# A change to a kernel

A Trainium2 kernel in Tile. Each change is traced through the code before it is run; then its result is given, and at the end why.

## The inputs

From the reference program:

~~~python
D_MODEL = 1024
BATCH = 1
SEQ = 1024
DEPTH = 2
GRID_W = 64
CTX_LEN = 256
EPS = 1e-6
F_GROUPS = 4
F_GROUP_DIM = D_MODEL // 16
F_WIDTH = F_GROUPS * F_GROUP_DIM
M_HEADS = 4
M_HEAD_DIM = 3 * D_MODEL // 32
M_WIDTH = M_HEADS * M_HEAD_DIM
M_CHUNK = 64
K_CONV = 5
A_HEADS = 4
A_NOPE = 64
A_ROPE = 32
A_V = 3 * D_MODEL // 32
A_WIDTH = A_HEADS * A_V
Q_LORA = D_MODEL // 4
KV_LORA = D_MODEL // 8
Q_BLOCK = 128
ROPE_THETA = 10000.0
MLP_HIDDEN = 4 * D_MODEL
IN_WIDTHS = (F_WIDTH, M_WIDTH, M_WIDTH, M_WIDTH, M_WIDTH, 4 * M_HEADS, Q_LORA, KV_LORA, A_ROPE)
IN_WIDTH = F_WIDTH + 4 * M_WIDTH + 4 * M_HEADS + Q_LORA + KV_LORA + A_ROPE
MIX_WIDTH = F_WIDTH + M_WIDTH + A_WIDTH
kernel_name = "hybrid_fourier_mlstm_mla_dit_block"
_drawn_inputs = setup_inputs
def setup_inputs(seed: int = 0) -> dict:
    key = jax.random.key(seed)
    ks = jax.random.split(key, 24)
    nrm = lambda k, shape, s: jax.random.normal(k, shape, jnp.float32) * s
    gain = lambda k, shape: 1.0 + 0.02 * jax.random.normal(k, shape, jnp.float32)
    f_bias = jnp.linspace(3.0, 6.0, M_HEADS, dtype=jnp.float32)
    z = jnp.zeros((M_HEADS,), jnp.float32)
    gate_base = jnp.concatenate([z, f_bias, z, f_bias])
    return {
        "x": nrm(ks[0], (BATCH, SEQ, D_MODEL), 1.0),
        "c": nrm(ks[1], (BATCH, D_MODEL), 1.0),
        "ctx": nrm(ks[2], (BATCH, CTX_LEN, D_MODEL), 1.0),
        "c_ctx": nrm(ks[3], (D_MODEL,), 1.0),
        "w_mod": nrm(ks[4], (DEPTH, D_MODEL, 6 * D_MODEL), 0.5 * D_MODEL ** -0.5),
        "b_mod": nrm(ks[5], (DEPTH, 6 * D_MODEL), 0.01),
        "g_norm1": gain(ks[6], (DEPTH, D_MODEL)),
        "g_norm2": gain(ks[7], (DEPTH, D_MODEL)),
        "w_in": nrm(ks[8], (DEPTH, D_MODEL, IN_WIDTH), D_MODEL ** -0.5),
        "b_gates": gate_base[None, :] + nrm(ks[9], (DEPTH, 4 * M_HEADS), 0.1),
        "conv_qk": nrm(ks[10], (DEPTH, K_CONV, 2 * M_WIDTH), K_CONV ** -0.5),
        "g_mlstm": gain(ks[11], (DEPTH, M_WIDTH)),
        "g_q_norm": gain(ks[12], (DEPTH, Q_LORA)),
        "g_kv_norm": gain(ks[13], (DEPTH, KV_LORA)),
        "w_uq": nrm(ks[14], (DEPTH, Q_LORA, A_HEADS * (A_NOPE + A_ROPE)), Q_LORA ** -0.5),
        "w_ukv": nrm(ks[15], (DEPTH, KV_LORA, A_HEADS * (A_NOPE + A_V)), KV_LORA ** -0.5),
        "w_out": nrm(ks[16], (DEPTH, MIX_WIDTH, D_MODEL), MIX_WIDTH ** -0.5),
        "w_up": nrm(ks[17], (DEPTH, D_MODEL, MLP_HIDDEN), D_MODEL ** -0.5),
        "w_down": nrm(ks[18], (DEPTH, MLP_HIDDEN, D_MODEL), MLP_HIDDEN ** -0.5),
        "g_final": gain(ks[19], (D_MODEL,)),
    }
def setup_inputs(seed=0):
    import zlib
    import numpy as np
    out = dict(_drawn_inputs(seed))
    spreads = {}
    factors = {'ctx': 3.681,
     'g_norm1': 8.0,
     'g_norm2': 4.488,
     'g_mlstm': 8.0,
     'g_q_norm': 8.0,
     'g_kv_norm': 8.0,
     'g_final': 2.858}
    for name, (base, spread) in spreads.items():
        noise = np.random.default_rng([zlib.crc32(name.encode()), seed]).standard_normal(out[name].shape)
        drawn = base * np.exp(spread * noise) if base else spread * noise
        out[name] = __import__('jax').numpy.asarray(drawn.astype(out[name].dtype))
    for name, factor in factors.items():
        out[name] = (out[name] * factor).astype(out[name].dtype)
    return out
~~~

## The kernel

This version passes the check below. Parts that the changes do not touch are left out, as marked.

~~~python
import concourse.bass as bass
import concourse.tile as tile
from concourse import mybir
F32 = mybir.dt.float32
F32R = mybir.dt.float32r
I32 = mybir.dt.int32
AF = mybir.ActivationFunctionType
ALU = mybir.AluOpType
AX = mybir.AxisListType
PSUM = bass.MemoryType.PSUM
D = 1024
NL = 1024
NCX = 256
NT = NL + NCX
EPS = 1e-6
HID = 4096
BLK = [(0, 512, 0), (512, 512, 0), (1024, 256, 1)]
V_C, V_BM, V_G1, V_G2, V_GF, V_CV, V_GM, V_GQ, V_GK, V_BG = 0, 16, 112, 128, 144, 152, 212, 218, 222, 224
NV = 226
C_ID, C_CC, C_SS, C_MK, C_AR, C_RP, C_AC = 0, 128, 256, 384, 640, 1152, 2176
# ... lines 21 to 26 stand in the diff
    def nm(s):
        uid[0] += 1
        return f"{s}_{uid[0]}"
    seen, alias = {}, {}
    def T(pool, shape, dt=F32, tag=None, **kw):
        if tag in alias:
            tag, kw = alias[tag], {}
            if isinstance(tag, tuple):
                pool, tag = tag
        assert kw == seen.setdefault((id(pool), tag), kw) or not kw, tag
        kw = seen[(id(pool), tag)]
        return pool.tile(list(shape), dt, tag=tag, name=nm(tag), **kw)
    keep = []
    class Pools:
        def __init__(self):
            self.l = []
        def __call__(self, name, bufs=1, side="left", space=None):
            kw = dict(name=nm(name), bufs=bufs, reuse_waits="tile")
            if space is not None:
                kw["space"] = space
            else:
                kw["side"] = side
            cm = tc.tile_pool(**kw)
            p = cm.__enter__()
            keep.append(p)
            self.l.append(cm)
            return p
        def close(self):
            for cm in reversed(self.l):
                cm.__exit__(None, None, None)
            self.l = []
    V, S, G, PE = nc.vector, nc.scalar, nc.gpsimd, nc.tensor
    def f32(ap):
        return ap.bitcast(F32)
    dram = Pools()
    dp = dram("dram", space=bass.MemoryType.DRAM)
    def DT(name, shape):
        return T(dp, shape, F32, tag=name)
    cpool = Pools()
    cst = cpool("const")
    ident = T(cst, [128, 128], tag="cst")
    nc.sync.dma_start(ident, A["cst"][:, :128])
    vec = T(cst, [128, NV], tag="vec")
    nc.sync.dma_start(vec, A["vec"])
    ones = T(cst, [128, 128], tag="ones")
    V.memset(ones, 1.0)
    modT = [T(cst, [128, 2, 48], tag=f"mod{l}") for l in range(2)]
# ... lines 74 to 80 stand in the diff
    V.memset(kcol[:, 1:2], 2.282174203884313)
    def mm3(ps, lh, ll, rh, rl, first, last):
        PE.matmul(ps, lh, rh, start=first, stop=False)
        PE.matmul(ps, lh, rl, start=False, stop=False)
        PE.matmul(ps, ll, rh, start=False, stop=last)
    def split(dst, src, hi=None, lo=None):
        (hi or S).activation(dst[0], src, AF.Copy) if (hi is None or hi is S) else hi.tensor_copy(dst[0], src)
        (lo or G).tensor_tensor(dst[1], src, f32(dst[0]), ALU.subtract)
    ring = None
    NRING = 10
    wcnt = [0, 9]
    def wunit(src):
        f = T(ring, [128, 512], tag="wf", bufs=3)
        nc.sync.dma_start(f, src)
        r = T(ring, [128, 2, 512], F32R, tag="wr", bufs=NRING)
        wcnt[0] += 1
        split((r[:, 0], r[:, 1]), f, lo=V if wcnt[0] < wcnt[1] and wcnt[0] % 2 else G)
        return r
    def rstd_small(y, v, n, pool, rows=128):
        hv = T(pool, [128, 16], tag="rs_h")[:rows, :n]
        V.tensor_scalar(hv, v, -0.5, None, ALU.mult)
        V.tensor_scalar(y.bitcast(I32), v.bitcast(I32), -0.5, 1597463007.0, ALU.mult, ALU.add)
        t = T(pool, [128, 16], tag="rs_t")[:rows, :n]
        for _ in range(3):
# ... lines 105 to 116 stand in the diff
        rstd_small(y[:, :nt], v[:, :nt], nt, pool)
        dg = T(pool, [128, 512], tag="rb_d")
        pb = T(psp, [128, 512], tag=tag)
        for t in range(nt):
            sl = slice(t * 128, (t + 1) * 128)
            V.tensor_scalar(dg[:, sl], ident, y[:, t:t + 1], None, ALU.mult)
            PE.matmul(pb[:, sl], ones, dg[:, sl], start=True, stop=True)
        return pb
    xs = [DT(f"xs{b}", [128, 8, BLK[b][1]]) for b in range(3)]
    dq = DT("dq", [384, NT])
    dk = DT("dk", [384, NT])
    dv = DT("dv", [NT, 768])
    du = DT("du", [256, NT])
    dg_ = DT("dgt", [16, NT])
# ... lines 131 to 136 left out
    dW = DT("dW", [104, 128])
    dy = DT("dy", [1024, NT])
    dC = DT("dC", [2, 10, 96, 388])
    dsm = DT("dsm", [4, 3, 512])
    drc = DT("drc", [4, 3, 512])
# ... lines 142 to 148 stand in the diff
                yield
        sb = T(pool, [4, 512], tag="gvs")
        V.tensor_copy(sb, ps[:4, :])
        p2 = T(psp[1], [128, 512], tag=tags[1])
        for i in range(4):
            PE.matmul(p2[:, 2 * i:2 * i + 2], sb[:, i * 128:(i + 1) * 128], sel, start=True, stop=True)
        V.tensor_tensor(
            modT[l][:, :, c * 4:(c + 1) * 4],
            p2[:, 0:8].rearrange("p (j w) -> p w j", w=2),
            vec[:, V_BM + 48 * l + 4 * c:V_BM + 48 * l + 4 * c + 4].unsqueeze(1).to_broadcast([128, 2, 4]),
            ALU.add)
        if c == 3:
            make_G(l, 0)
# ... lines 162 to 167 stand in the diff
    def pull(g, n):
        for _ in range(n):
            try:
                next(g)
            except StopIteration:
                return False
        return True
    def make_G(l, i):
        for w in range(2):
# ... lines 177 to 189 stand in the diff
        for k in range(8):
            t = T(pool, [128, 512], tag="md_t")[:, :n]
            V.scalar_tensor_tensor(t, xt[:, k, :], Gm[l][i][:, w, k:k + 1], R[:, :n], ALU.mult, ALU.mult)
            sh = modT[l][:, w, 24 * i + k:24 * i + k + 1]
            if k % 2 == 0:
                S.activation(h[:, 0, k, :], t, AF.Identity, bias=sh)
                V.scalar_tensor_tensor(h[:, 1, k, :], t, sh, f32(h[:, 0, k, :]), ALU.add, ALU.subtract)
            else:
                S.activation(t, t, AF.Identity, bias=sh)
                split((h[:, 0, k, :], h[:, 1, k, :]), t)
    big = {}
    def open_ring(sd):
        nonlocal ring
        ring = Pools()
        rp = ring("ring", side=sd)
        closer, ring = ring, rp
        return closer
    def open_big(sd, b):
        p = Pools()
        big[b] = p("big", side=sd)
        return p
    def h_tile(b):
        return T(big[b], [128, 2, 8, BLK[b][1]], F32R, tag=f"A{b}")
    side = "right"
    other = "left"
    rings = [open_big(side, 0), open_big(side, 2), open_ring(side), open_big(side, 1)]
    hT = [h_tile(b) for b in range(3)]
    def open_ip(sd):
        p = Pools()
# ... lines 219 to 226 stand in the diff
    xp = st("xp", side=other)
    xT = [T(xp, [128, 8, BLK[b][1]], tag=f"x{b}") for b in range(3)]
    ss = [T(xp, [128, BLK[b][1]], tag=f"ss{b}") for b in range(3)]
    wk = st("startup", side=other)
    seen[(id(wk), "sm")] = dict(bufs=3)
    seen[(id(wk), "gw")] = dict(bufs=6)
    alias["md_t"] = alias["rb_d"] = "sm"
    alias["sq"] = "gw"
    def in_psum():
        p = Pools()
        return p, p("psm", bufs=4, space=PSUM), p("pst", bufs=2, space=PSUM), p("psg", bufs=2, space=PSUM)
    ipp, psm, pst, psg = in_psum()
    gt = T(wk, [128, 16], tag="sm")
# ... lines 240 to 247 stand in the diff
        if b:
            S.copy(xT[b][:, :, 0:1], modT[0][:, 0, 0:8].unsqueeze(2))
        for q in range(4):
            nc.sync.dma_start(xT[b][:, 2 * q:2 * q + 2], A["x"][:, 2 * q:2 * q + 2, t0:t0 + n])
        for k in range(8):
            if k:
                sq = T(wk, [128, 512], tag="sq")
            dst = sq if k else ss[b]
            S.activation(dst[:, :n], xT[b][:, k], AF.Square)
            if k:
                V.tensor_tensor(ss[b][:, :n], ss[b][:, :n], sq[:, :n], ALU.add)
        if b == 0:
            R = rstd_bcast(ss[b], n, D, wk, pst, "t")
# ... lines 261 to 278 left out
    gv = gemv([(0, c) for c in range(4)], ipwk, (psg, pst), ("gv", "t"), load=wunit0)
# ... lines 280 to 292 left out
    for l in range(2):
        last = l == 1
        ctx_all = not last
        ap_ = Pools()
        if l:
            side, other = other, side
            ip, ipwk = open_ip(side)
        wk = ipwk
        prep = ap_("prep", side=other)
        krw = T(prep, [128, NT], tag="krw")
        ckn = T(prep, [128, 2, NT], F32R, tag="ckn")
        cqn = T(prep, [128, 2, 2, NT], F32R, tag="cqn")
        aT = T(prep, [128, 104], tag="aT")
        wkT = T(prep, [128, 104], tag="wkT")
        flT = T(prep, [128, 104], tag="flT")
        decb = T(prep, [96, 80], tag="decb")
        wq = T(prep, [128, 2, 1024], F32R, tag="wq")
# ... lines 310 to 319 stand in the diff
            for k in range(8):
                w_ = r[k // 2]
                mm3(ps[:, :n], w_[:, 0, k % 2, sl], w_[:, 1, k % 2, sl], hT[b][:, 0, k, :], hT[b][:, 1, k, :], k == 0, k == 7)
            return ps
        todo = [6, 0, 1, 5, 4, 3, 7, 8]
        ahead = [unit(l, 2) if l else unit0]
        def fetch():
# ... lines 327 to 334 stand in the diff
        cv = Pools()
        cvp = cv("cv", side=other)
# ... lines 337 to 343 stand in the diff
            if len(tiles) > 1:
                pair = T(cvp, [128, 1286], tag=("rb", "ac")[nlow // 2 % 2])
            for j in range(len(tiles)):
                ps = fm(r, tiles[j], b)
                o = pair[:, 512 * j:512 * j + 512] if len(tiles) > 1 else T(wk, [128, 512], tag="ev")
                S.copy(o[:, :n], ps[:, :n])
                raw.append(o)
                accum_ss(s2, o[:, :n], j, wk, n)
            R = rstd_bcast(s2, n, 128 * len(tiles), wk, pst, "t")
            for j, o in enumerate(raw):
                V.scalar_tensor_tensor(o[:, :n], o[:, :n], g[:, j:j + 1], R[:, :n], ALU.mult, ALU.mult)
                split((dst[:, 0, j, t0:t0 + n], dst[:, 1, j, t0:t0 + n]), o[:, :n], lo=V)
# ... lines 356 to 362 stand in the diff
                    mm3(ps[:, :256], hT[b][:, 0, k, sl], hT[b][:, 1, k, sl], r[k // 2][:, 0, k % 2, :], r[k // 2][:, 1, k % 2, :], k == 0, k == 7)
                rows = slice(t0 + t * 128, t0 + (t + 1) * 128)
                nv = (256, 128, 0)[u]
                o = T(wk, [128, 256], tag="vo")
                if nv:
                    S.copy(o[:, :nv], ps[:, :nv])
                if nv < 256:
                    S.activation(o[:, nv:], ps[:, nv:256], AF.Tanh, scale=0.5)
                nc.sync.dma_start(dv[rows, u * 256:(u + 1) * 256], o)
        r = unit_()
        r1 = unit_(False)
        for b in range(3):
            t0, n, w = BLK[b]
            if b < 2 or ctx_all:
                for i in range(2):
                    ps = fm(r, i, b)
                    o = T(wk, [128, 512], tag="ev")
                    S.copy(o[:, :n], ps[:, :n])
# ... lines 381 to 386 stand in the diff
            t0, n, w = BLK[b]
            ps = fm(r, 0, b)
            gst = T(wk, [16, 512], tag="gst")
            S.activation(gst[:, :n], ps[:16, :n], AF.Identity, bias=vec[:16, V_BG + l:V_BG + l + 1])
            nc.sync.dma_start(dg_[:, t0:t0 + n], gst[:, :n])
            S.copy(krw[64:128, t0:t0 + n], ps[64:128, :n])
            lownorm(r, (1,), b, vec[:, V_GK + l:V_GK + l + 1], ckn.unsqueeze(2))
            if b < 2 or ctx_all:
                lownorm(r1, (0, 1), b, vec[:, V_GQ + 2 * l:V_GQ + 2 * l + 2], cqn)
        fetch()
        gpp = Pools()
        gp = gpp("gp", side=other)
# ... lines 399 to 407 left out
        S.activation(ab, ab, AF.Exp, scale=-1.0)
# ... lines 409 to 465 left out
        nc.sync.dma_start(decb, ddc.partition_broadcast(96) if False else ddc.to_broadcast([96, 80]))
# ... lines 467 to 469 left out
        S.activation(wi, cm, AF.Exp, bias=mc[:, 0:1], scale=-1.0)
        nc.sync.dma_start(dW, wi)
        wkr = T(gp, [104, 128], tag="lf")
        S.activation(wkr, a_, AF.Exp, bias=mc[:, 1:2])
        V.tensor_tensor(cm, cm, bt, ALU.add)
        S.activation(cm, cm, AF.Exp, bias=kcol[:104, 1:2], scale=-1.0)
        for w_, src, n0 in ((wq, A["w_uq"][l], 1024), (wkv, A["w_ukv"][l], 640)):
            for c0 in range(0, n0, 512):
                c1 = min(n0, c0 + 512)
                f = T(ring, [128, 512], tag="wf", bufs=3)
# ... lines 480 to 486 stand in the diff
                    for src, dst in ((a_, aT), (wkr, wkT), (cm, flT)):
                        ps = T(pst, [128, 512], tag="t")
                        PE.transpose(ps[:, :104], src, ident[:104, :104])
# ... lines 490 to 521 stand in the diff
            v_tiles(r, 1, b)
# ... lines 523 to 528 stand in the diff
        ipp.close()
        alias.clear()
        for p_ in reversed(rings):
            p_.close()
        border = (0, 2, 1) if ctx_all else (0, 1)
        blocks = [(h, qb) for h in range(4) for qb in border]
        nb = len(border)
        xpp0 = Pools()
        xp0 = xpp0("x0", side=side)
        mx = Pools()
# ... lines 539 to 547 stand in the diff
            return slice(ci * 128, (ci + 1) * 128)
        def fourier(fo):
            tb = T(fo, [128, 4, 2, 2, 256], F32R, tag="tb")
            for i in range(4):
                nc.gpsimd.dma_start(tb[:, i], A["dft"][:, i])
            cc = T(fo, [128, 2, 128], tag="cc")
            nc.sync.dma_start(cc, A["cst"][:, C_CC:C_CC + 256].rearrange("p (d t) -> p d t", d=2))
            acol = T(fo, [128, 2], F32R, tag="acol")
            nc.gpsimd.dma_start(acol, A["cst"][:, C_AC:C_AC + 2])
            ar = tb[0:1, 3, 0, 0, :]
            nn = NT if ctx_all else NL
            CC, SS = cc[:, 0], cc[:, 1]
            for i in range(2):
                sl = slice(i * 128, (i + 1) * 128)
# ... lines 562 to 565 left out
                for (o, N, scl) in ((0, NL, 1.0), (NL, NCX, 2.0))[:2 if ctx_all else 1]:
# ... lines 567 to 604 left out
                    for q in range(2):
                        pa = T(psL, [128, 512], tag="l")
                        for e in ((1, 0) if lat else (0,)):
                            nt = 2 if lat else 1
# ... lines 609 to 620 left out
                    pa, pb = pp
# ... lines 622 to 633 left out
                    pc = T(psL, [128, 512], tag="l")
                    nt = 2 if lat else 1
# ... lines 636 to 643 left out
        def mlstm(mlp_):
# ... lines 645 to 654 left out
            for p in range(9):
                for d in range(2):
# ... lines 657 to 666 left out
                    wv = T(mlp_, [128, 4, 128], tag="Mb", bufs=2)
                    G.tensor_tensor(wv[:, :, :97], vc, wcol.unsqueeze(2).to_broadcast([128, 4, 97]), ALU.mult)
                    pc = T(psL, [128, 512], tag="l")
# ... lines 670 to 758 left out
        scale = 96.0 ** -0.5
        rope = T(kp, [128, NL], tag="rope")
        nc.sync.dma_start(rope[64:128], A["cst"][64:128, C_RP:C_RP + NL])
        KT = [T(xp0, [128, 4096], F32R, tag="x0")[:97, :2 * NT].rearrange("p (l t) -> p l t", l=2), T(kp, [97, 2, NT], F32R, tag="KT")]
        Vt = [T(atp, [128, 2, 2, 2, 97], F32R, tag=f"Vt{i}") for i in range(5)]
        Qs, Pr = {}, {}
        def k_rope():
# ... lines 766 to 771 left out
            for b in range(3):
                t0, n, w = BLK[b]
# ... lines 774 to 791 left out
        def k_piece(h, b):
            t0, n, w = BLK[b]
# ... lines 794 to 797 left out
            K = KT[h % 2]
            split((K[0:64, 0, tt], K[0:64, 1, tt]), ps[:64, :n], lo=V)
        def q_piece(h, b):
            t0, n, w = BLK[b]
            tt = slice(t0, t0 + n)
            Q = T(kp, [97, 2, 512], F32R, tag="Q", bufs=3)
            ps = T(psM, [128, 512], tag="m")
            for k in range(2):
                cols = slice(512 * k + 128 * h, 512 * k + 128 * h + 128)
                mm3(ps[:, :n], wq[:, 0, cols], wq[:, 1, cols], cqn[:, 0, k, tt], cqn[:, 1, k, tt], k == 0, k == 1)
            qf = T(kp, [96, 512], tag="qf")
            if w == 0:
                S.copy(qf[:64, :n], ps[:64, :n])
                q1 = T(kp, [96, 512], tag="q1")
                V.tensor_tensor(qf[64:96, :n], ps[64:96, :n], rope[64:96, tt], ALU.mult)
                V.tensor_tensor(q1[64:96, :n], ps[96:128, :n], rope[96:128, tt], ALU.mult)
                V.tensor_tensor(qf[64:96, :n], qf[64:96, :n], q1[64:96, :n], ALU.add)
            else:
# ... lines 816 to 844 stand in the diff
            nqt = nq // 128
            ya = T(atp, [97, 512], tag="ya", bufs=2)
            S.copy(ya[:, :nq], po[:97, :nq])
            nc.sync.dma_start(dsm[h, qb:qb + 1, :nq], ya[96:97, :nq])
            rc = T(atp, [128, 4], tag="rc", bufs=2)
            nc.sync.dma_start(rc[:, :nqt], dsm[h, qb, :nq].rearrange("(c p) -> p c", p=128))
            V.reciprocal(rc[:, :nqt], rc[:, :nqt])
            nc.sync.dma_start(drc[h, qb, :nq].rearrange("(c p) -> p c", p=128), rc[:, :nqt])
            Rb = T(atp, [96, 512], tag="Rb", bufs=2)
            nc.sync.dma_start(Rb[:, :nq], drc[h, qb:qb + 1, :nq].to_broadcast([96, nq]))
            G.tensor_tensor(ya[:96, :nq], ya[:96, :nq], Rb[:, :nq], ALU.mult)
            nc.sync.dma_start(dy[640 + 96 * h:736 + 96 * h, tt], ya[:96, :nq])
        xT, ss, yT, wo = [None] * 3, [None] * 3, [None] * 3, []
# ... lines 858 to 863 left out
        def load_y(b):
            t0, n, w = BLK[b]
            yT[b] = h_tile(b)
            for k in range(8):
                yf = T(wk, [128, 512], tag=("yf", "yf2")[k % 2])
                nc.sync.dma_start(yf[:, :n], dy[k * 128:(k + 1) * 128, t0:t0 + n])
                split((yT[b][:, 0, k], yT[b][:, 1, k]), yf[:, :n], lo=V)
        def out_tile(j, b):
            t0, n, w = BLK[b]
            r = wo[j]
            xo = T(wk, [128, 512], tag="xo", bufs=2)
            nc.sync.dma_start(xo[:, :n], xs[b][:, j] if l else A["x"][:, j, t0:t0 + n])
            ps = T(psm, [128, 512], tag="mm")
            for k in range(8):
                mm3(ps[:, :n], r[k // 4][:, 0, k % 4], r[k // 4][:, 1, k % 4], yT[b][:, 0, k], yT[b][:, 1, k], k == 0, k == 7)
            V.scalar_tensor_tensor(xT[b][:, j], ps[:, :n], modT[l][:, w, 16 + j:17 + j], xo[:, :n], ALU.mult, ALU.add)
            accum_ss(ss[b], xT[b][:, j], j, wk, n)
# ... lines 881 to 890 left out
        tot = sum(steps[:-1])
        def side_work():
            nonlocal fq, mlq
            if mlq is not None:
                quota["m"] += quota["rm"]
                while quota["m"] >= 1:
                    quota["m"] -= 1
                    if not pull(gm_, 1):
                        mlq.close()
                        mlq = None
                        fq = Pools()
                        quota["g"] = fourier(fq("fo", side=other))
                        break
            elif quota["g"] is not None:
                quota["f"] += quota["rf"]
                while quota["f"] >= 1:
                    quota["f"] -= 1
                    if not pull(quota["g"], 1):
                        quota["g"] = None
# ... lines 910 to 916 stand in the diff
            bg = []
            if qb == 0:
                for b in border[1:]:
                    bg += prepare(h, b)
            elif qb == 1 and h < 3:
                bg = [lambda b=b: k_piece(h + 1, b) for b in range(3)] + prepare(h + 1, 0)
            lastb = bi == len(blocks) - 1
            if lastb:
                while mlq is not None or quota["g"] is not None:
# ... lines 926 to 931 left out
                wk = atp
                pm0 = Pools()
                psm = pm0("psm0", bufs=2, space=PSUM)
                x_tiles(xp0, (0,))
            Q, K = Qs[h, qb], KT[h % 2]
            po = T(psV, [128, 512], tag="v")
            nbg = len(bg)
            for i, kt in enumerate(kts):
# ... lines 940 to 942 left out
                S.activation(pf[:, :nq], ps[:, :nq], AF.Exp, scale=scale)
                PT = T(atp, [128, 2, 512], F32R, tag="PT", bufs=5)
                split((PT[:, 0, :nq], PT[:, 1, :nq]), pf[:, :nq], lo=(V, G, G)[kt % 3])
                v = Vt[kt // 2]
                mm3(po[:97, :nq], v[:, 0, kt % 2, h % 2], v[:, 1, kt % 2, h % 2], PT[:, 0, :nq], PT[:, 1, :nq], i == 0, i == len(kts) - 1)
                if h == 1 and qb == 1 and kt % 2:
# ... lines 949 to 952 left out
                    side_work()
                elif i == 0:
                    wo.append(wtile(A["w_out"][l, 0]))
                    for b in border[:-1]:
# ... lines 957 to 965 stand in the diff
        rings.append(open_big(other, 1))
# ... lines 967 to 996 stand in the diff
        NG = HID // 256
        ss = [T(xp if b else xp0, [128, BLK[b][1]], tag=f"ss{b}") for b in range(nb)]
        def up_block(wu, b):
            n = BLK[b][1]
            res = []
            for g in range(2):
                ps = T(psu, [128, 512], tag="u")
                for k in range(8):
                    mm3(ps[:, :n], wu[g][k // 4][:, 0, k % 4], wu[g][k // 4][:, 1, k % 4], h2[b][:, 0, k], h2[b][:, 1, k], k == 0, k == 7)
                rr = T(wk, [128, 512], tag="rr", bufs=2)
                S.activation(rr[:, :n], ps[:, :n], AF.Relu)
                V.scalar_tensor_tensor(rr[:, :n], ps[:, :n], 0.0, rr[:, :n], ALU.max, ALU.mult)
                a = T(wk, [128, 2, 512], F32R, tag="a", bufs=6)
# ... lines 1010 to 1016 stand in the diff
            for j in range(8):
                ps = T(psd, [128, 512], tag="d")
                sl = slice(j % 4 * 128, (j % 4 + 1) * 128)
                for i in range(2):
                    wd_ = wd[i][j // 4]
                    mm3(ps[:, :n], wd_[:, 0, sl], wd_[:, 1, sl], a[i][:, 0, cs_], a[i][:, 1, cs_], i == 0, i == 1)
# ... lines 1023 to 1041 stand in the diff
                    late.pop()()
                late.append(lambda: mod_next(b))
        late = []
        def mod_next(b):
# ... lines 1046 to 1061 stand in the diff
        pull(gv, 1000)
        last_down(*pend)
        if late:
            late.pop()()
        mp.close()
        alias.clear()
        xpp.close()
        xpp0.close()
    for p_ in reversed(rings):
        p_.close()
    cpool.close()
    dram.close()
def host_arrays(inputs):
# ... lines 1075 to 1081 stand in the diff
    cols = [np.concatenate([R(1792, 1808), np.resize(R(1792, 1808), 48), kr, partner(kr), R(2064, 2192)]), R(1808, 2064)]
    cols += [R(a, a + 256) for a in (0, 256, 512, 768, 1024, 1280, 1536)]
    w = g["w_in"].reshape(2, 8, 128, -1).transpose(0, 2, 1, 3)
    A["w_in"] = np.ascontiguousarray(np.stack([w[..., i] for i in cols], axis=1))
    qi = []
    for h in range(4):
        b = np.arange(96 * h, 96 * h + 96)
        qi += [b, partner(b[64:])]
    w = g["w_uq"].reshape(2, 2, 128, 384).transpose(0, 2, 1, 3)[..., np.concatenate(qi)]
    A["w_uq"] = np.ascontiguousarray(w.reshape(2, 128, 1024))
    ki = [R(160 * h, 160 * h + 64) for h in range(4)] + [R(160 * h + 64, 160 * h + 160) for h in range(4)]
    A["w_ukv"] = np.ascontiguousarray(g["w_ukv"][..., np.concatenate(ki)])
    A["w_out"] = np.ascontiguousarray(g["w_out"].reshape(2, 8, 128, 8, 128).transpose(0, 3, 2, 1, 4).reshape(2, 8, 128, 1024))
    A["w_up"] = np.ascontiguousarray(g["w_up"].reshape(2, 8, 128, 32, 128).transpose(0, 3, 2, 1, 4).reshape(2, 32, 128, 1024))
# ... lines 1096 to 1137 left out
def make(A, dbg=None):
# ... lines 1139 to 1147 left out
def kernel(**inputs):
    from concourse.bass_utils import run_bass_kernel_spmd
    A = host_arrays(inputs)
# ... lines 1151 to 1154 left out
~~~

## The check

Each version is built for the chip and then run in the instruction-level simulator with its race detector on. The run must end, and the outputs must be finite and agree with the reference within bounds. A version can fail by a data race, a semaphore race, a deadlock, NaN or inf, wrong values, a read of memory that it has not written, or a refusal by the build. The simulator fills memory that was never written with NaN and refuses most reads of bytes that still belong to an earlier tile. Tile gives a tile its slot at its first write; tiles of one tag take their slots in the order in which the code first writes them, while other ready work may be reordered; a deadlock over slots is found when the kernel is built.

## Change 1, to the kernel above

~~~diff
--- before.py
+++ after.py
@@ -21,6 +21,17 @@
 NCST = 2178
 BIG = 1e30
 RM = 0.7
+GX = 48
+OR = 3
+LOW = 0
+GR = (2, 0, 2, 2, 2, 1)
+RF = 0.18
+LT = (3,)
+PK0 = (1, 2, 4, 5, 7)
+PK1 = (1, 3, 5, 7)
+PK2 = ()
+SE0, SE1 = 0, 1
+ORD = (-2, -1, 0, 1, 0, 2, 1, 2)
 def build(tc, A, out, dbg=None):
     nc = tc.nc
     uid = [0]
@@ -74,7 +85,6 @@
     Gm = [[T(cst, [128, 2, 8], tag=f"G{l}{i}") for i in range(2)] for l in range(2)]
     gmh = T(cst, [128, 6], tag="gmh")
     V.tensor_scalar(gmh, vec[:, V_GM:V_GM + 6], 0.5, None, ALU.mult)
-    cs = T(cst, [128, 8, 4], F32R, tag="cs")
     sel = T(cst, [4, 2], tag="sel")
     V.tensor_tensor(sel, ident[:4, 0:2], ident[:4, 2:4], ALU.add)
     kcol = T(cst, [128, 4], tag="kcol")
@@ -105,12 +115,11 @@
             V.tensor_tensor(t, y, y, ALU.mult)
             V.tensor_tensor(t, t, hv, ALU.mult)
             V.scalar_tensor_tensor(y, t, 1.5, y, ALU.add, ALU.mult)
-    def rstd_bcast(ss, n, width, pool, psp, tag, pa=None):
+    def rstd_bcast(ss, n, width, pool, psp, tag):
         nt = n // 128
-        if pa is None:
-            pa = T(psp, [128, 512], tag=tag)
-            for t in range(nt):
-                PE.matmul(pa[:, t:t + 1], ss[:, t * 128:(t + 1) * 128], ones[:, 0:1], start=True, stop=True)
+        pa = T(psp, [128, 512], tag=tag)
+        for t in range(nt):
+            PE.matmul(pa[:, t:t + 1], ss[:, t * 128:(t + 1) * 128], ones[:, 0:1], start=True, stop=True)
         v = T(pool, [128, 4], tag="rb_v")
         V.tensor_scalar(v[:, :nt], pa[:, :nt], 1.0 / width, EPS, ALU.mult, ALU.add)
         y = T(pool, [128, 4], tag="rb_y")
@@ -142,7 +151,7 @@
     def gemv_round(l, c, pool, psp, tags, load=wunit):
         ps = T(psp[0], [128, 512], tag=tags[0])
         for k in range(8):
-            r = load(A["w_mod"][l, k * 128:(k + 1) * 128, c * 512:(c + 1) * 512])
+            r = load(A["w_md"][k * 128:(k + 1) * 128, c * 512:(c + 1) * 512])
             for hl in range(2):
                 PE.matmul(ps[:4, :], cs[:, k, :], r[:, hl, :], start=k + hl == 0, stop=k + hl == 8)
             if k < 7:
@@ -162,6 +171,34 @@
         if c == 9:
             make_G(l, 1)
         yield
+    def gemv_v(l, tiles, psp, tag, pool, wt):
+        ga = T(cst, [128, 2, 48], tag="ga")
+        for kh in range(2):
+            cb = []
+            for w in range(2):
+                pc = T(psp, [128, 512], tag=tag)
+                for t in range(4):
+                    dg = T(pool, [128, 128], tag="dg")
+                    V.tensor_scalar(dg, ident, cf[:, 4 * kh + t, w:w + 1], None, ALU.mult)
+                    PE.matmul(pc[:, t * 128:(t + 1) * 128], ones, dg, start=True, stop=True)
+                cb.append(pc)
+                yield
+            for j in tiles:
+                f = T(wt[0], [128, 512], tag=wt[1])
+                nc.sync.dma_start(f, A["w_mt"][l, j, :, 512 * kh:512 * kh + 512])
+                for w in range(2):
+                    junk = T(cst, [128, 512], mybir.dt.bfloat16, tag="junk")
+                    V.scalar_tensor_tensor(junk, f, 1.0, cb[w], ALU.mult, ALU.mult, accum_out=(ga, modT[l])[kh][:, w, j:j + 1])
+                yield
+        a, n = tiles[0], len(tiles)
+        r = slice(a, a + n)
+        m = modT[l][:, :, r]
+        V.tensor_tensor(m, m, ga[:, :, r], ALU.add)
+        V.tensor_tensor(m, m, vec[:, V_BM + 48 * l + a:V_BM + 48 * l + a + n].unsqueeze(1).to_broadcast([128, 2, n]), ALU.add)
+        for i in range(2):
+            if 8 + 24 * i in tiles:
+                make_G(l, i)
+        yield
     def gemv(todo, *a, **kw):
         for l, c in todo:
             yield from gemv_round(l, c, *a, **kw)
@@ -177,13 +214,13 @@
             sc = modT[l][:, w, 8 + 24 * i:16 + 24 * i]
             V.scalar_tensor_tensor(Gm[l][i][:, w], sc, 1.0, vec[:, (V_G1, V_G2)[i] + 8 * l:(V_G1, V_G2)[i] + 8 * l + 8],
                                    ALU.add, ALU.mult)
-    def accum_ss(ss, x, j, pool, n):
+    def accum_ss(ss, x, j, pool, n, eng=None):
         if j == 0:
             S.activation(ss[:, :n], x, AF.Square)
         else:
             sq = T(pool, [128, 512], tag="sq")
             S.activation(sq[:, :n], x, AF.Square)
-            G.tensor_tensor(ss[:, :n], ss[:, :n], sq[:, :n], ALU.add)
+            (eng or G).tensor_tensor(ss[:, :n], ss[:, :n], sq[:, :n], ALU.add)
     def modulate(l, i, b, xt, ss, h, pool, psp, tag):
         n, w = BLK[b][1], BLK[b][2]
         R = rstd_bcast(ss, n, D, pool, psp, tag)
@@ -219,8 +256,9 @@
         e = p("ev", side=sd)
         w = p("wk", side=sd)
         seen[(id(e), "ev")] = dict(bufs=2)
+        seen[(id(w), "gt")] = dict(bufs=2)
         alias["rb_d"] = "sq"
-        alias["gvs"] = alias["vo"] = alias["ev"] = (e, "ev")
+        alias["gst"] = alias["gvs"] = alias["vo"] = alias["ev"] = (e, "ev")
         return p, w
     ip, ipwk = open_ip(side)
     st = Pools()
@@ -240,8 +278,9 @@
     V.tensor_scalar(gt, vec[:, V_C:V_C + 16], 0.5, None, ALU.mult)
     th = T(wk, [128, 16], tag="gth")
     S.activation(th, gt, AF.Tanh)
-    cf = T(wk, [128, 8, 2], tag="gcf")
+    cf = T(cst, [128, 8, 2], tag="cf")
     V.scalar_tensor_tensor(cf.rearrange("p k w -> p w k"), th.rearrange("p (w k) -> p w k", w=2), 1.0, gt.rearrange("p (w k) -> p w k", w=2), ALU.add, ALU.mult)
+    cs = T(wk, [128, 8, 4], F32R, tag="cs")
     split((cs[:, :, 0:2], cs[:, :, 2:4]), cf, lo=V)
     def load_x(b):
         t0, n, _ = BLK[b]
@@ -310,10 +349,13 @@
         wkv = T(prep, [128, 2, 640], F32R, tag="wkv")
         if l:
             ipp, psm, pst, psg = in_psum()
-        gv = gemv([(0, c) for c in range(4, 12)] if l == 0 else [], wk, (psg, pst), ("gv", "t"))
-        u_ = 0
+        gv = gemv_v(0, range(16, GX), psg, "gv", wk, (wk, "gt")) if l == 0 else iter(())
+        rate = GR[0]
+        def bpull(n):
+            with tc.high_priority(offset=-LOW):
+                pull(gv, n)
         def fm(r, i, b):
-            pull(gv, 2 if u_ > 2 else 1)
+            bpull(rate)
             n = BLK[b][1]
             ps = T(psm, [128, 512], tag="mm")
             sl = slice(i * 128, (i + 1) * 128)
@@ -327,8 +369,6 @@
             if todo:
                 ahead.append(unit(l, todo.pop(0)))
         def unit_(pre=True):
-            nonlocal u_
-            u_ += 1
             if pre:
                 fetch()
             return ahead.pop(0)
@@ -337,7 +377,7 @@
         nlow = 0
         def lownorm(r, tiles, b, g, dst):
             t0, n, w = BLK[b]
-            s2 = T(wk, [128, 512], tag="s2", bufs=2)
+            s2 = T(wk, [128, 512], tag="s2")
             raw = []
             nonlocal nlow
             nlow += 1
@@ -356,7 +396,7 @@
         def v_tiles(r, u, b):
             t0, n, w = BLK[b]
             for t in range(n // 128):
-                pull(gv, 1)
+                bpull(rate)
                 ps = T(psm, [128, 512], tag="mm")
                 for k in range(8):
                     sl = slice(t * 128, (t + 1) * 128)
@@ -381,6 +421,7 @@
                     nc.sync.dma_start(du[i * 128:(i + 1) * 128, t0:t0 + n], o[:, :n])
             v_tiles(r1, 0, b)
         fetch()
+        rate = GR[1]
         r = unit_()
         r1 = unit_(False)
         for b in range(3):
@@ -480,7 +521,8 @@
                 nc.sync.dma_start(f[:, :c1 - c0], src[:, c0:c1])
                 split((w_[:, 0, c0:c1], w_[:, 1, c0:c1]), f[:, :c1 - c0])
         cvh = vec[:, V_CV + 30 * l:V_CV + 30 * l + 30]
-        for ti in (4, 5, 2, 3, 0, 1):
+        for n_, ti in enumerate((4, 5, 2, 3, 0, 1)):
+            rate = GR[2 + n_ // 2]
             if ti % 2 == 0:
                 r = unit_()
                 if ti == 0:
@@ -490,32 +532,28 @@
                         V.tensor_copy(dst, ps[:, :104])
             dst = (dq, dk)[ti // 3]
             cx = ctx_all or ti >= 3
-            W = 1286 if cx else 1028
             i = ti % 3
-            if True:
-                rb = T(cvp, [128, 1286], tag="rb")
-                G.memset(rb[:, 0:2], 0.0)
-                G.memset(rb[:, 1026:1028], 0.0)
-                if cx:
-                    G.memset(rb[:, 1284:1286], 0.0)
-                for b in range(3 if cx else 2):
-                    t0, n, w = BLK[b]
-                    ps = fm(r, ti % 2, b)
-                    o0 = 2 + t0 + 2 * w
-                    S.activation(rb[:, o0:o0 + n], ps[:, :n], AF.Copy, scale=0.5)
-                ac = T(cvp, [128, 1286], tag="ac")
-                W4 = W - 4
-                wv = cvh[:, ti * 5:ti * 5 + 5]
-                V.tensor_scalar(ac[:, :W4], rb[:, :W4], wv[:, 0:1], None, ALU.mult)
+            rb = T(cvp, [128, 1286], tag="rb")
+            G.memset(rb[:, 0:2], 0.0)
+            G.memset(rb[:, 1026:1028], 0.0)
+            if cx:
+                G.memset(rb[:, 1284:1286], 0.0)
+            ac = T(cvp, [128, 1286], tag="ac")
+            wv = cvh[:, ti * 5:ti * 5 + 5]
+            rows = slice(i * 128, (i + 1) * 128)
+            for b in range(3 if cx else 2):
+                t0, n, w = BLK[b]
+                ps = fm(r, ti % 2, b)
+                o0 = 2 + t0 + 2 * w
+                S.activation(rb[:, o0:o0 + n], ps[:, :n], AF.Copy, scale=0.5)
+                c0, c1 = ((0, 510), (510, 1024), (1026, 1282))[b]
+                V.tensor_scalar(ac[:, c0:c1], rb[:, c0:c1], wv[:, 0:1], None, ALU.mult)
                 for k in range(1, 5):
-                    V.scalar_tensor_tensor(ac[:, :W4], rb[:, k:k + W4], wv[:, k:k + 1], ac[:, :W4], ALU.mult, ALU.add)
-                S.activation(rb[:, :W4], ac[:, :W4], AF.Tanh)
-                V.scalar_tensor_tensor(ac[:, :W4], rb[:, :W4], 1.0, ac[:, :W4], ALU.add, ALU.mult)
-                rows = slice(i * 128, (i + 1) * 128)
-                nc.sync.dma_start(dst[rows, :NL], ac[:, :NL])
-                if cx:
-                    nc.sync.dma_start(dst[rows, NL:], ac[:, NL + 2:NL + 2 + NCX])
-        pull(gv, 1000)
+                    V.scalar_tensor_tensor(ac[:, c0:c1], rb[:, c0 + k:c1 + k], wv[:, k:k + 1], ac[:, c0:c1], ALU.mult, ALU.add)
+                S.activation(rb[:, c0:c1], ac[:, c0:c1], AF.Tanh)
+                V.scalar_tensor_tensor(ac[:, c0:c1], rb[:, c0:c1], 1.0, ac[:, c0:c1], ALU.add, ALU.mult)
+                nc.sync.dma_start(dst[rows, c0 - 2 * w:c1 - 2 * w], ac[:, c0:c1])
+        rate = GR[5]
         r = unit_()
         r1 = unit_(False)
         for b in ((0, 2, 1) if ctx_all else (2, 0, 1)):
@@ -523,6 +561,7 @@
             p0 = tc.cur_priority
             if b < 2 or ctx_all:
                 v_tiles(r1, 2, b)
+        pull(gv, 1000)
         gpp.close()
         cv.close()
         ip.close()
@@ -539,9 +578,8 @@
         kp = mx("kp", side=side)
         atp = mx("at", side=side)
         psS = mx("psS", bufs=2, space=PSUM)
-        psT = mx("psT", bufs=1, space=PSUM)
         psV = mx("psV", bufs=1, space=PSUM)
-        psM = mx("psM", bufs=2, space=PSUM)
+        psM = mx("psM", bufs=3, space=PSUM)
         lq = Pools()
         psL = lq("psL", bufs=2, space=PSUM)
         def tok(ci):
@@ -816,29 +854,28 @@
                 S.copy(qf[:, :n], ps[:96, :n])
             split((Q[:96, 0, :n], Q[:96, 1, :n]), qf[:, :n], lo=G)
             Qs[h, b] = Q
-        def max_piece(h, qb, qs):
-            q0, nq, w = BLK[qb]
+        def max_piece(h, qb, qs, i):
             Q, K = Qs[h, qb], KT[h % 2]
-            if qs == 0:
-                Pr[h, qb] = T(psT, [128, 512], tag="t")
-            pr = Pr[h, qb]
-            kbs = [0, 1, 2] if w == 0 else [2]
-            mx4 = T(atp, [128, 4], tag="mx4", bufs=2)
-            for i, b in enumerate(kbs):
-                t0, n, _ = BLK[b]
-                ps = T(psM, [128, 512], tag="m")
-                PE.matmul(ps[:, :n], Q[:96, 0, qs * 128:qs * 128 + 128], K[:96, 0, t0:t0 + n], start=True, stop=True)
-                V.tensor_reduce(mx4[:, i:i + 1], ps[:, :n], AX.X, ALU.max)
-            m1 = mx4
-            if len(kbs) > 1:
-                m1 = T(atp, [128, 1], tag="m1", bufs=2)
-                V.tensor_reduce(m1, mx4[:, :len(kbs)], AX.X, ALU.max)
-            PE.transpose(pr[0:1, qs * 128:(qs + 1) * 128], m1[:, 0:1], ident)
-            if qs == nq // 128 - 1:
-                split((Q[96:97, 0, :nq], Q[96:97, 1, :nq]), pr[0:1, :nq], lo=V)
+            if (h, qb) not in Pr:
+                Pr[h, qb] = T(atp, [128, 4, 4], tag="mx", bufs=2)
+            t0, n, _ = BLK[i]
+            ps = T(psM, [128, 512], tag="m")
+            PE.matmul(ps[:, :n], Q[:96, 0, qs * 128:qs * 128 + 128], K[:96, 0, t0:t0 + n], start=True, stop=True)
+            V.tensor_reduce(Pr[h, qb][:, qs, i:i + 1], ps[:, :n], AX.X, ALU.max)
+        def max_row(h, qb, kbs):
+            Q, nq = Qs[h, qb], BLK[qb][1]
+            nt = nq // 128
+            m1 = T(atp, [128, 4], tag="m1", bufs=2)
+            V.tensor_reduce(m1[:, :nt], Pr[h, qb][:, :nt, kbs[0]:kbs[-1] + 1], AX.X, ALU.max)
+            pr = T(psM, [128, 512], tag="m")
+            for t in range(nt):
+                PE.transpose(pr[0:1, t * 128:(t + 1) * 128], m1[:, t:t + 1], ident)
+            split((Q[96:97, 0, :nq], Q[96:97, 1, :nq]), pr[0:1, :nq], lo=V)
         def prepare(h, qb):
+            kbs = [0, 1, 2] if qb < 2 else [2]
             r = [lambda: q_piece(h, qb)]
-            return r + [lambda qs=qs: max_piece(h, qb, qs) for qs in range(BLK[qb][1] // 128)]
+            r += [lambda qs=qs, i=i: max_piece(h, qb, qs, i) for qs in range(BLK[qb][1] // 128) for i in kbs]
+            return r + [lambda: max_row(h, qb, kbs)]
         def finish(h, qb, po):
             q0, nq, w = BLK[qb]
             tt = slice(q0, q0 + nq)
@@ -910,7 +947,7 @@
                         break
         nm_ = 18 + 4 * (10 if ctx_all else 8) - len(bg) + 1
         nf_ = (7 if ctx_all else 4) * 2 + 1
-        quota = dict(m=0.0, f=0.0, g=None, rm=nm_ / (tot * RM), rf=nf_ / (tot * 0.18))
+        quota = dict(m=0.0, f=0.0, g=None, rm=nm_ / (tot * RM), rf=nf_ / (tot * RF))
         for bi, (h, qb) in enumerate(blocks):
             q0, nq, w = BLK[qb]
             kts = list(range(10)) if w == 0 else [8, 9]
@@ -957,9 +994,11 @@
                         load_y(b)
                 elif i in (1, 3, 5, 7):
                     wo.append(wtile(A["w_out"][l, len(wo)]))
-                    out_tile(len(wo) - 2, 0)
+                    if i in LT:
+                        out_tile(LT.index(i), 0)
             finish(h, qb, po)
-        out_tile(4, 0)
+        for j in range(len(LT), 5):
+            out_tile(j, 0)
         pm0.close()
         alias.clear()
         mx.close()
@@ -967,30 +1006,39 @@
         xpp = Pools()
         xp = xpp("x12", side=side)
         x_tiles(xp, (1, 2)[:nb - 1])
+        mp = Pools()
+        wk = mp("wk", side=side)
+        seen[(id(wk), "rr")] = dict(bufs=2)
+        seen[(id(wk), "a")] = dict(bufs=6)
         op = Pools()
-        wk = op("wk", side=side, bufs=2)
-        seen[(id(wk), "md_t")] = dict(bufs=4)
-        psm = op("psm", bufs=6, space=PSUM)
+        mdp = op("md", side=side)
+        seen[(id(mdp), "md")] = dict(bufs=2 if ctx_all else 4)
+        alias.update(xo="a", yf="a", yf2="a", sq="rr", md_t=(mdp, "md"), rb_d=(mdp, "md"))
+        alias["dg"] = "rr"
+        psm = op("psm", bufs=4, space=PSUM)
         pst = op("pst", bufs=2, space=PSUM)
+        psg = op("psg", bufs=2, space=PSUM)
+        gv = gemv_v(0, range(GX, 48), psg, "gv", wk, (ring, "wf")) if l == 0 and GX < 48 else iter(())
         for b in border[1:]:
             if b == 1:
                 load_y(b)
             for j in range(5):
+                pull(gv, OR)
                 out_tile(j, b)
         for j in range(5, 8):
             wo.append(wtile(A["w_out"][l, j]))
         h2 = []
         for b in range(nb):
             for j in range(5, 8):
+                pull(gv, OR if b else 1000)
                 out_tile(j, b)
             h2.append(h_tile(b))
             modulate(l, 1, b, xT[b], ss[b], h2[b], wk, pst, "t")
         op.close()
-        mp = Pools()
-        wk = mp("wk", side=side)
+        alias.clear()
         alias["sq"] = alias["rb_d"] = "rr"
         alias["md_t"] = "a"
-        alias["gvs"] = "rr"
+        alias["dg"] = "rr"
         psu = mp("psu", bufs=3, space=PSUM)
         psd = mp("psd", bufs=3, space=PSUM)
         pst = mp("pst", bufs=2, space=PSUM)
@@ -1010,7 +1058,7 @@
                 split((a[:, 0, :n], a[:, 1, :n]), rr[:, :n], lo=V)
                 res.append(a)
             return res
-        def down_block(wd, b, a, g, c0=0, n=None):
+        def down_block(wd, b, a, g, c0=0, n=None, eng=None):
             w = BLK[b][2]
             n = n or BLK[b][1]
             cs_ = slice(c0, c0 + n)
@@ -1023,19 +1071,36 @@
                 xj = xT[b][:, j, cs_]
                 V.scalar_tensor_tensor(xj, ps[:, :n], modT[l][:, w, 40 + j:41 + j], xj, ALU.mult, ALU.add)
                 if g == NG - 1:
-                    accum_ss(ss[b][:, cs_], xj, j, wk, n)
-        def final(b, c0, n):
+                    accum_ss(ss[b][:, cs_], xj, j, wk, n, (None, V)[eng or 0])
+        def final(b, c0, n, psp, tag, pk):
             cs_ = slice(c0, c0 + n)
-            R = rstd_bcast(ss[b][:, cs_], n, D, wk, pst, "t")
+            R = rstd_bcast(ss[b][:, cs_], n, D, wk, psp, tag)
+            Rs = T(wk, [128, 512], tag="Rs", bufs=2)
+            S.copy(Rs[:, :n], R[:, :n])
+            yield
             for k in range(8):
-                o = T(wk, [128, 512], tag="a")
-                V.scalar_tensor_tensor(o[:, :n], xT[b][:, k, cs_], vec[:, V_GF + k:V_GF + k + 1], R[:, :n], ALU.mult, ALU.mult)
+                o = T(wk, [128, 512], tag="o", bufs=6)
+                g_ = vec[:, V_GF + k:V_GF + k + 1]
+                if k in pk:
+                    S.activation(xT[b][:, k, cs_], xT[b][:, k, cs_], AF.Copy, scale=g_)
+                    G.tensor_tensor(o[:, :n], xT[b][:, k, cs_], Rs[:, :n], ALU.mult)
+                else:
+                    V.scalar_tensor_tensor(o[:, :n], xT[b][:, k, cs_], g_, R[:, :n], ALU.mult, ALU.mult)
                 nc.sync.dma_start(out[:, k, BLK[b][0] + c0:BLK[b][0] + c0 + n], o[:, :n])
+            yield
         def last_down(wd, b, a, g):
             if last:
-                for c0, n in (((0, 512),) if b == 0 else ((0, 256), (256, 256))):
-                    down_block(wd, b, a, g, c0, n)
-                    final(b, c0, n)
+                if b == 0:
+                    down_block(wd, b, a, g)
+                    return
+                alias["sq"] = "sq"
+                seen[(id(wk), "sq")] = dict(bufs=2)
+                f = [final(0, 0, 512, pst, "t", PK0), final(1, 0, 256, pst, "t", PK1), final(1, 256, 256, psu, "u", PK2)]
+                for o_ in ORD:
+                    if o_ < 0:
+                        down_block(wd, b, a, g, 256 * (o_ + 2), 256, (SE0, SE1)[o_ + 2])
+                    else:
+                        pull(f[o_], 1)
             else:
                 down_block(wd, b, a, g)
                 if late:
@@ -1046,16 +1111,16 @@
             nc.sync.dma_start(xs[b], xT[b])
             hT[b] = h_tile(b)
             modulate(l + 1, 0, b, xT[b], ss[b], hT[b], wk, pst, "t")
-        gv = gemv([(1, c) for c in range(12)] if l == 0 else [], wk, (pst, pst), ("t", "t"))
+        gv = gemv_v(1, range(48), pst, "t", wk, (ring, "wf")) if l == 0 else iter(())
         pend = None
         for g in range(NG):
             wu = [wtile(A["w_up"][l, 2 * g + i]) for i in range(2)]
             wd = [[wunit(A["w_dn"][l, 2 * g + i][:, 512 * q:512 * q + 512]) for q in range(2)] for i in range(2)]
             for b in range(nb):
                 a = up_block(wu, b)
-                if late:
+                if late and not last:
                     late.pop()()
-                pull(gv, 2)
+                pull(gv, 3)
                 if pend is not None:
                     (down_block if pend[3] < NG - 1 else last_down)(*pend)
                 pend = (wd, b, a, g)
@@ -1075,7 +1140,9 @@
     import numpy as np
     g = {k: np.asarray(v) for k, v in inputs.items()}
     f = np.float32
-    A = {"x": np.ascontiguousarray(np.concatenate([g["x"][0], g["ctx"][0]]).reshape(NT, 8, 128).transpose(2, 1, 0)), "w_mod": np.ascontiguousarray(g["w_mod"])}
+    A = {"x": np.ascontiguousarray(np.concatenate([g["x"][0], g["ctx"][0]]).reshape(NT, 8, 128).transpose(2, 1, 0))}
+    A["w_md"] = np.ascontiguousarray(g["w_mod"][0, :, :2048])
+    A["w_mt"] = np.ascontiguousarray(g["w_mod"].transpose(0, 2, 1)).reshape(2, 48, 128, 1024)
     kr = np.arange(2192, 2224)
     partner = lambda i: i.reshape(2, 2, 8)[:, ::-1].reshape(-1)
     R = lambda a, b: np.arange(a, b)
~~~

### Trace

1. Hunks in order.
 - Constants: GX=48, LT=(3,), ORD and others.
 - `cs` moves from `cst` to the startup pool; `cf` moves into `cst`.
 - `rstd_bcast` loses `pa`; `gemv_round` reads `w_md`.
 - New `gemv_v` uses `ga`, `junk`, `dg`, two PSUM tiles and a weight tag.
 - `accum_ss` gains `eng`.
 - `open_ip`: tag `gt` with 2 buffers, `gst` aliased to `ev`; `s2` drops to one buffer.
 - `bpull`/`rate` replace `u_`.
 - The convolution is chunked per block.
 - psT is removed and psM grows to 3 banks; `max_piece` is split, with a new `max_row`.
 - LT scheduling of `out_tile`.
 - Pool `mp` opens before `op`, with new aliases.
 - `final` becomes a generator, driven by ORD in `last_down`.
 - Host arrays `w_md` and `w_mt`.

2. `gemv_v` values. `pc[:, t*128+m]` is the column sum of `ident*cf[:,4kh+t,w]`, so it holds cf[m,4kh+t,w] on every partition. `f` is `w_mt[l,j,:,512kh:512kh+512]`, and the host transposes to (2,6144,1024) and reshapes to 48 by 128, so row p of tile j is output column 128j+p. The contraction index is 512kh+128t+m on both sides. kh=0 sums go to `ga`, kh=1 sums to `modT[l]`, then both and the bias `V_BM+48l+j` are added. For l=0, tiles are 16..47: only those columns of `ga` and `modT` are added, so unwritten `ga[:,:,0:16]` is not read. `32 in tiles` gives make_G(0,1); G(0,0) comes from round c==3. The startup rounds read columns 0..2047 of layer 0, exactly `w_md`.

3. Is the vector instruction legal? It takes SBUF `f` and one PSUM input, `cb[w]`, which respects the one-PSUM-input limit the Trainium skill gives for VectorE. `junk` is bf16 in SBUF and its value is never read; the accumulated column lands in an fp32 tile. Whether the builder's precision test looks at `junk` or at the accumulator is not printed, nor is the reduction used by `accum_out`; this stays a residual risk.

4. Do the two held `cb` banks starve anybody? In the projection stage they sit in psg, tag gv, two slots, while `rstd_bcast` uses pst. Printed lines show no other psg user. In the MLP they occupy both `t` slots of pst, which `mod_next` also needs through `modulate`. Yields are 2*(2+48)+1=101; three pulls per (g,b) finish in trip 34 of 48, at g=11. `last_down` first runs at g=15, so the slots are free. `pull(gv, 1000)` is then empty. Weight tile `f` and `dg` never stay live over a yield.

5. Projection pulls for l=0: 2*(2+32)+1=69 yields, all taken before `ip.close()`. `rate` is read at call time in the enclosing scope, with indices 0..5 all present. `gst` in the two `ev` slots: gst, then lownorm's `o`, each released by its own chain; nothing holds a third.

6. Convolution, with tanh written back over `rb`. Block 0: `ac[0:510]` reads rb[0:514], which the memset and the copy into 2..513 filled. Tanh overwrites rb[0:510]. Block 1: 510..1024 reads rb[510:1028]; 510..513 are untouched by that tanh, 514..1025 are new, 1026..1027 zero. Block 2: 1026..1282 reads rb[1026:1286]; the previous tanh stopped at 1024, data is 1028..1283, and zeros stand at both ends. Stores go to columns 0..510, 510..1024 and 1024..1280. Complete and correct.

7. Attention maxima. For qb<2, `Pr` gets columns 0..2 for qs 0..3, and `max_row` reads `[:, :4, 0:3]`. For qb=2, nt=2 and only column 2 is written and read. No unwritten column is touched. Each `max_row` follows its pieces in the list. Banks: psS 2, psV 1, psM 3, psL 2, total 8. With psm0 of 2 replacing psL, again 8; the close of `lq` stands in omitted lines.

8. Output tiles. At i=3, `wo` has three entries and `out_tile(0,0)` runs; after `finish`, j=1..4 run with `wo` of length 5. Five wtiles of two units hold the ten ring slots, and the next three are requested only after the j<5 tiles of all blocks, so slots return first.

9. Space in the `op` stage, l=0, bytes: const about 4544 with `ga` and `junk`; big pools 32768+16384+32768; ring 6144+40960; x and ss 18432+18432+9216; wk `rr` 4096, `a` 24576, small tiles 192; md 4096. Total 212608 against about 208 KiB. It fits, narrowly. For l=1, wk adds Rs 4096, o 12288, sq 4096 and md is 8192; with no block-2 pool or x tile the sum is 211584. The omitted reopening of the rings is not printed; border `(0, 1)` has no use for block 2 there. In the projection stage growth is about 2 KiB, and its total depends on omitted gate tiles.

10. PSUM in that stage: psm 4, pst 2, psg 2 = 8, closed before psu 3, psd 3, pst 2. Aliases map xo, yf to `a`, sq to `rr`, md_t and rb_d to `md`; the preset `seen` entries agree with the later explicit `bufs=2` and `bufs=6`.

11. ORD (-2,-1,0,1,0,2,1,2). Suspicion: can f[0]'s R, still needed, block f[1] in the two `t` slots? pa0 and R0 take both; pa0 is freed after its read, pa1 takes that slot, is freed, and R1 takes it, since slots come from a free pool at first write. R0 need not go first. f[2] uses `u` with three slots. Rs: two live at once, the third is requested after f[0] finishes. Temporaries rb_v, rb_y and rb_d end within the first pull. Closed.

12. `final` operands: the S scale by `g_` is a [128,1] pointer, which the ACTIVATE description allows; the GpSimd multiply reads the SBUF copy Rs, not PSUM. xT is rewritten in place only for k in pk, after all sums of squares. Block 0's `ss` is completed in its own `down_block`; block 1's halves cover 0..255 and 256..511. `sq` has its own preset of 2 buffers.

13. Weighing: no printed line leads to a failure. The riskiest new access is R1's slot in pst while R0 is live, closed by pa1's release. Remaining doubts are the bf16 `junk` accumulation form and tight SBUF sums with omitted gate tiles. The forecast is that the version passes.

Verdict before the run: it passes the check (chance of passing: 75 in 100).

### Result

The version passed the check.

## Why change 1 passed

A near version read memory that it had not written, or went out of bounds:

~~~text
RuntimeError: Attempt to read data for sbuf tensor G10_10_70 (id: 13) accessed memory that's uninitialized
~~~

From that version to this one (the hunks that bear on the fault; 7 others are left out):

~~~diff
--- before.py
+++ after.py
@@ -1114,5 +1121,5 @@
                 if late and not last:
                     late.pop()()
-                pull(gv, 2)
+                pull(gv, 3)
                 if pend is not None:
                     (down_block if pend[3] < NG - 1 else last_down)(*pend)
~~~

The easiest place to break is the handover from layer 0's MLP to layer 1. `modulate(l + 1, 0, b, ...)` inside `mod_next` reads `Gm[l][i][:, w, k:k + 1]` with l=1, i=0, the tile tagged `G10`. Its only writer is `make_G(1, 0)`, in the tail of `gemv_v(1, range(48), ...)`.

That generator yields 2*(2+48)=100 times before its tail, so the tail runs at the 101st pull. The MLP loop has 16*3=48 trips. `late` is first filled in trip 47, when `last_down` takes block 0, and trip 48 runs `late.pop()()` before its own pull. So 47 trips must deliver 101 pulls.

`pull(gv, 3)` reaches 102 in trip 34, well before that. The near version's `pull(gv, 2)` had made 94, so the matrix-vector sums were unfinished and `G10` unwritten. `pull(gv, 1000)` stands after the loop, too late. The message names tensor `G10_10_70` as uninitialized, which fits only this tile.

The deciding rule comes from the check and the message: a read of never-written SBUF bytes by a vector instruction, as here, is refused. The seven other hunks between the two versions are not printed; the shown one alone moves the pulls before trip 48 from 94 to 141, past the 101 needed. A run on a chip is not run.

The trace in hindsight. The forecast was right. Step 4 decided it: its 101 yields, completion in trip 34 at g=11 and first `last_down` at g=15 all recount correctly. But it used them only to say "the slots are free". It never asked whether `Gm[1][0]` and `modT[1]` are written before `mod_next` reads them, which the same count closes. Step 13 accordingly picked R1's slot as the riskiest access.

Step 4 is false in "Printed lines show no other psg user": the startup `gv = gemv(..., (psg, pst), ("gv", "t"), ...)` uses psg under the same tag.

The result settles step 3's doubt about bf16 `junk` and step 9's tight sums, 212608 and 211584 bytes, both recounted. Steps 7 and 9 rested partly on left-out lines: the close of `lq`, the ring reopening and the gate tiles.

To carry over. When a generator spread over a loop produces a value that a later call in that loop reads, count its yields including the tail, and compare with the pulls made before the first reader, not before the loop's end.
